# A change to a kernel

A Trainium2 kernel in Tile for eight cores. Each change is traced through the code before it is run; then its result is given, and at the end why.

## The inputs

From the reference program:

~~~python
D_MODEL = 1024
BATCH = 1
SEQ = 512
DEPTH = 1
N_BRANCH = 4
BRANCH_WIDTH = 512
EPS = 1e-6
Q_BLOCK = 128
GM_GROUPS = 4
GM_CHUNK = 128
GM_GROUP_DIM = BRANCH_WIDTH // GM_GROUPS
DSA_HEADS = 4
DSA_HEAD_DIM = BRANCH_WIDTH // DSA_HEADS
DSA_LATENT = 128
IDX_HEADS = 4
IDX_DIM = 64
TOPK_MAX = 256
CONV_WIDTH = 3
FOX_HEADS = 4
FOX_HEAD_DIM = BRANCH_WIDTH // FOX_HEADS
W = BRANCH_WIDTH
IN_SPLITS = (
    W, W, W,
    W, DSA_LATENT, IDX_HEADS * IDX_DIM, IDX_DIM, IDX_HEADS, W,
    W, W, W, W,
    W, W, W, FOX_HEADS, W,
    N_BRANCH * D_MODEL,
)
IN_WIDTH = sum(IN_SPLITS)
kernel_name = "hybrid_parallel_gated_mixers"
_drawn_inputs = setup_float32
def setup_float32(seed: int = 0) -> dict:
    key = jax.random.key(0)
    ks = jax.random.split(key, 16)
    f32 = jnp.float32
    nrm = lambda k, shp, sc: jax.random.normal(k, shp, f32) * sc
    return {
        'x': nrm(ks[0], (BATCH, SEQ, D_MODEL), 1.0),
        'norm_g': 1.0 + nrm(ks[1], (DEPTH, D_MODEL), 0.05),
        'w_in': nrm(ks[2], (DEPTH, D_MODEL, IN_WIDTH), D_MODEL ** -0.5),
        'gm_ln_g': 1.0 + nrm(ks[3], (DEPTH, W), 0.05),
        'gm_ln_b': nrm(ks[4], (DEPTH, W), 0.02),
        'gm_w_s': nrm(ks[5], (DEPTH, GM_GROUPS, GM_CHUNK, GM_CHUNK), GM_CHUNK ** -0.5),
        'gm_b_s': 1.0 + nrm(ks[6], (DEPTH, GM_GROUPS, GM_CHUNK), 0.1),
        'dsa_kv_g': 1.0 + nrm(ks[7], (DEPTH, DSA_LATENT), 0.05),
        'dsa_w_uk': nrm(ks[8], (DEPTH, DSA_HEADS, DSA_LATENT, DSA_HEAD_DIM), DSA_LATENT ** -0.5),
        'dsa_w_uv': nrm(ks[9], (DEPTH, DSA_HEADS, DSA_LATENT, DSA_HEAD_DIM), DSA_LATENT ** -0.5),
        'conv_w': nrm(ks[10], (DEPTH, CONV_WIDTH, W), CONV_WIDTH ** -0.5),
        'fox_b_f': jax.random.uniform(ks[11], (DEPTH, FOX_HEADS), f32, minval=1.0, maxval=4.0),
        'w_branch': nrm(ks[12], (DEPTH, N_BRANCH, W, D_MODEL), W ** -0.5),
        'w_out': nrm(ks[13], (DEPTH, D_MODEL, D_MODEL), 0.5 * D_MODEL ** -0.5),
        'final_g': 1.0 + nrm(ks[14], (D_MODEL,), 0.05),
    }
def setup_float32(seed=0):
    import zlib
    import numpy as np
    out = dict(_drawn_inputs(seed))
    spreads = {}
    factors = {'gm_ln_g': 8.0, 'gm_ln_b': 51.332, 'gm_b_s': 3.536, 'dsa_kv_g': 8.0, 'fox_b_f': 29.088}
    for name, (base, spread) in spreads.items():
        noise = np.random.default_rng([zlib.crc32(name.encode()), seed]).standard_normal(out[name].shape)
        drawn = base * np.exp(spread * noise) if base else spread * noise
        out[name] = __import__('jax').numpy.asarray(drawn.astype(out[name].dtype))
    for name, factor in factors.items():
        out[name] = (out[name] * factor).astype(out[name].dtype)
    return out
def setup_inputs():
    return {k: jnp.asarray(v).astype(jnp.bfloat16) for k, v in setup_float32(0).items()}
~~~

## The kernel

This version passes the check below. Parts that the changes do not touch are left out, as marked.

~~~python
from concourse import mybir
import concourse.bass as bass
import numpy as np
from concourse.libnrt import PhysicalAddress, get_dma_mask_from_physical, physical_to_logical_core_id
BF = mybir.dt.bfloat16
F32 = mybir.dt.float32
F32R = mybir.dt.float32r
I16 = mybir.dt.int16
AF = mybir.ActivationFunctionType
ALU = mybir.AluOpType
GROUPS = [list(range(8))]
BIG = 2.0 ** 100
SCALE = 128.0 ** -0.5
NB = 16
def input_shard_spec():
    g = ("core_b", "hbm")
    return {
        "x": (None, ("core_a", "core_b", "hbm"), None),
        "gm_w_s": (None, g, None, None),
        "gm_b_s": (None, g, None),
        "gm_ln_g": (None, g),
        "gm_ln_b": (None, g),
        "fox_b_f": (None, g),
    }
def _chip_cores(arm, node):
    cores = range(arm % 128 // 8 * 8, arm % 128 // 8 * 8 + 8)
    return {physical_to_logical_core_id(k, node) % 8: k for k in cores}
def _positions():
    i = np.arange(128)
    pos = np.zeros((8, 128, 3), np.float32)
    for r in range(8):
        pos[r, :, 0] = 64 * r + i % 64
        for qt in range(2):
            pos[r, :, 1 + qt] = 256 * qt + 64 * (i // 32) + 32 * (r // 4) + i % 32
    return pos
def kernel(tc, ins, outs):
# ... lines 37 to 41 left out
    E = mybir.EngineType
    with tc.sbuf_pool(name="sb", bufs=1) as pool, tc.psum_pool(name="ps", bufs=1) as pp, tc.manual_schedule(
        engines={E.PE, E.Activation, E.DVE, E.Pool, E.SP}
    ):
        def T(name, shape, dt=BF, tag=None, bufs=1):
            if tag is None:
                return pool.tile(shape, dt, name=name)
            return pool.tile(shape, dt, name=name, tag=tag, bufs=bufs)
        def F2(name, shape=(128, 512)):
            return T(name, list(shape), F32, "f2k", 8)
        def P(name, shape, dt, tag, bufs):
            return pp.tile(list(shape), dt, name=name, tag=tag, bufs=bufs)
        def pj(name, shape=(128, 512), dt=F32):
            return P(name, shape, dt, "pj", 3)
        def at(name, shape=(128, 512), dt=F32):
            return P(name, shape, dt, "at", 2)
        def sm(name, shape=(128, 512), dt=F32):
            return P(name, shape, dt, "sm", 1)
        def br(name, shape=(128, 512), dt=F32):
            return P(name, shape, dt, "br", 2)
        def gate(dst):
            g.memset(dst[(slice(0, 1),) * len(dst.shape)], 0.0)
        def load(dst, src):
            nc.sync.dma_start(out=dst, in_=src)
        x_hr = T("x_hr", [128, 512])
# ... lines 67 to 96 left out
        def wtile(name, n):
            return T(name, [128, 8, n])
        def wload(w, expr, n):
            load(w[:], win[:, :, bass.ds(expr, n)])
# ... lines 101 to 114 left out
        lsx = T("lsx", [128, 8], F32)
# ... lines 116 to 130 left out
        g_r = T("g_r", [128, 8, 4, 64])
# ... lines 132 to 136 left out
        with tc.collective(replica_groups=GROUPS, shared_outs=shared, sems=10) as cc:
            def a2a(i, dst, src):
                cc.remote_dma_broadcast_einops(dst, src, remote_sem=cc.sems[i], rearrange="R p (S f) -> S p R f")
            def recv(i, tile):
                cc.wait_inc(cc.sems[i], 16, acquire=[tile[:]])
# ... lines 142 to 185 left out
            def H(k):
                return hall[k // 4][:, k % 4].rearrange("p r f -> p (r f)")
            c_ps = br("c_ps", (64, 128))
            q_p = at("q_p", (64, 256))
            ki_p = at("ki_p", (64, 68))
            def mm_sp(x, o, c0, n, start, stop):
                for k in range(8):
                    t.matmul(o, lhsT=x[:, k, :], rhs=w_sp[k // 4][:, k % 4, c0:c0 + n], start=start and k == 0, stop=stop and k == 7)
# ... lines 194 to 207 left out
            def q4(ap):
                return ap.rearrange("p (h f) -> p h f", h=4).unsqueeze(2).to_broadcast([64, 4, 2, 64])
            def q5(ap):
                return ap.rearrange("p (h d f) -> p h d f", h=4, d=2)
# ... lines 212 to 216 left out
            v.tensor_tensor(out=tin[:, 192:256], in0=kif[:], in1=tin[:, 128:192], op=ALU.subtract)
            tt_p = sm("tt_p", (128, 10, 64), BF)
            for j in (0, 1):
                t.transpose(tt_p[:, j, :], tin[:, 128 * j:128 * j + 128], identb[0:64, 0:64])
# ... lines 221 to 228 left out
            def mm_kd(k0):
                for k in range(k0, k0 + 4):
                    t.matmul(kd_p[:], lhsT=w_dk[:, k, :], rhs=H(k), start=k == 0, stop=k == 7)
            kdT = T("kdT", [128, 512])
            w_dv = T("w_dv", [128, 8, 129])
            gate(w_dv[:])
            load(w_dv[:, :, 0:128], win[:, :, bass.ds(6084 + h_i * 128, 128)])
            load(w_dv[:, :, 128:129], win[:, :, bass.ds(6596 + h_i, 1)])
            w_av = wtile("w_av", 128)
            wload(w_av, 512 + h_i * 128, 128)
# ... lines 239 to 242 left out
            bff = T("bff", [128, 1])
            load(bff[:], ins["fox_b_f"][0].partition_broadcast(128))
            w_g = [T("w_g%d" % i, [128, 8, 256]) for i in range(2)]
            gws = T("gws", [128, 128])
            load(gws[:], ins["gm_w_s"][0, 0])
            gbs = T("gbs", [1, 128])
            load(gbs[:], ins["gm_b_s"][0])
            lng = T("lng", [128, 128])
            load(lng[:], ins["gm_ln_g"][0].partition_broadcast(128))
            lnb = T("lnb", [128, 128])
            load(lnb[:], ins["gm_ln_b"][0].partition_broadcast(128))
            w_c = wtile("w_c", 256)
            wload(w_g[0], 7112 + pid * 512, 256)
# ... lines 256 to 281 left out
            def HP(k):
                return hp[:, k].rearrange("p r f -> p (r f)")
            cmd = []
            for qt in range(2):
                m = T("cmd%d" % qt, [128, 512])
                v.tensor_scalar(out=m[:], in0=kidx[:], scalar1=pos[:, 1 + qt:2 + qt], scalar2=-BIG, op0=ALU.is_gt, op1=ALU.mult)
                cmd.append(m)
            dots = [at("dots0"), at("dots1")]
            for i in range(2):
                for l in range(2):
# ... lines 292 to 298 left out
            def mm_vd(kb):
                for k in range(8):
                    t.matmul(vd_p[kb // 2][:, kb % 2, :], lhsT=H(k)[:, 128 * kb:128 * kb + 128], rhs=w_dv[:, k, :], start=k == 0, stop=k == 7)
            mm_vd(0)
            sc_p = sm("sc_p")
            for i in range(2):
                t.matmul(sc_p[:], lhsT=wd[i][:], rhs=sw[:, i, :], start=i == 0, stop=i == 1)
# ... lines 306 to 315 left out
            qs = T("qs", [128, 512], I16)
            v.scalar_tensor_tensor(out=qs[:], in0=s0[:], scalar=inv[:], in1=cneg[:], op0=ALU.mult, op1=ALU.add)
            ff = T("ff", [128, 4], F32)
            vd = T("vd", [128, 4, 128])
# ... lines 320 to 322 left out
            R = {}
            queues = {e: [] for e in ("PE", "ACT", "DVE", "POOL", "SP")}
            done = set()
            def op(eng, name, deps=()):
                def reg(fn):
                    queues[eng].append((name, tuple(deps), fn))
                    return fn
                return reg
            def flush():
                while any(queues.values()):
                    moved = False
                    for e in queues:
                        while queues[e] and all(d in done for d in queues[e][0][1]):
                            nm, _, fn = queues[e].pop(0)
                            fn()
                            done.add(nm)
                            moved = True
                    assert moved, {e: q[0][:2] for e, q in queues.items() if q}
            zf = zq_r[:].rearrange("p r b f -> p (r b) f")
            cf = c_r[:].rearrange("p r b f -> p (r b) f")
            gf = g_r[:].rearrange("p r b f -> p (r b f)").rearrange("p (n j f) -> p n j f", n=4, j=8)
            vas = F2("vas", (128, 4, 128))
            st = T("st", [128, 4, 6], F32)
            zst = T("zst", [128, 8, 2, 64])
            gst = T("gst", [128, 8, 4, 64])
            ls, pre = lsx[:, 0:4], lsx[:, 4:8]
            wb = {n: T("wb%d" % n, [128, 4, 1024]) for n in range(4)}
            w_uk = T("w_uk", [128, 4, 128])
            w_uv = T("w_uv", [128, 4, 128])
            cw = T("cw", [128, 3, 4])
            cw12 = T("cw12", [12, 128])
            fg = T("fg", [128, 512])
            w_o = [T("w_o%d" % i, [128, 2, 1024]) for i in range(4)]
            wov = ins["w_out"][0].rearrange("(k p) c -> p k c", p=128)
            def wb_load(n):
                for i in range(2):
                    load(wb[n][:, 2 * i:2 * i + 2, :], ins["w_branch"][0, n].rearrange("(w p) d -> p w d", p=128)[:, 2 * i:2 * i + 2, :])
            @op("SP", "ld1", ["gate1"])
            def _():
                load(w_uk[:], ins["dsa_w_uk"][0].rearrange("h l d -> l h d"))
                load(cw12[:], ins["conv_w"][0].rearrange("j (b p) -> (j b) p", p=128))
                wb_load(3)
            @op("SP", "ld2", ["gate2"])
            def _():
                wb_load(2)
                load(w_uv[:], ins["dsa_w_uv"][0].rearrange("h l d -> l h d"))
                wb_load(0)
            @op("SP", "ld3", ["gate3"])
            def _():
                wb_load(1)
            @op("SP", "ld3b", ["gate3b"])
            def _():
                for i in range(4):
                    load(w_o[i][:], wov[:, 2 * i:2 * i + 2, :])
            @op("SP", "ld4", ["gate4"])
            def _():
                for hf in range(2):
                    load(fg[64 * hf:64 * hf + 64, :], ins["final_g"][512 * hf:512 * hf + 512].partition_broadcast(64))
            def mm8(out_, lhs, rhs):
                for k in range(8):
                    t.matmul(out_, lhsT=lhs(k), rhs=rhs(k), start=k == 0, stop=k == 7)
            @op("PE", "va")
            def _():
                p = R["va"] = pj("va_p", (128, 4, 128))
                for c in range(4):
                    mm8(p[:, c, :], lambda k: H(k)[:, 128 * c:128 * c + 128], lambda k: w_av[:, k, :])
            def pe_proj(name, w, off):
                @op("PE", name)
                def _():
                    p = R[name] = pj(name + "_p")
                    mm8(p[:], lambda k: w[:, k, off:off + 128], H)
            def pe_half(name, w):
                @op("PE", name)
                def _():
                    p = R[name] = pj(name + "_p", (128, 256))
                    mm8(p[:], lambda k: w[:, k, :], HP)
            pe_proj("z0", w_zq, 0)
            pe_proj("z1", w_zq, 128)
            pe_half("qd", w_dq)
            pe_half("ua", w_au)
            @op("PE", "cum", ["lsx"])
            def _():
                p = R["cum"] = sm("cum_p", (128, 4))
                t.matmul(p[:], lhsT=tri, rhs=ls, start=True, stop=False)
                t.matmul(p[:], lhsT=ones_f[:], rhs=pre, start=False, stop=True)
            pe_proj("g0", w_g[0], 0)
            @op("PE", "ck", ["cumb"])
            def _():
                p = R["ck"] = sm("ck_p")
                for kb in range(4):
                    t.matmul(p[:, 128 * kb:128 * kb + 128], lhsT=R["cumb"][:, kb, :], rhs=ident, start=True, stop=True)
            pe_proj("g1", w_g[0], 128)
            @op("PE", "ws", ["ld1"])
            def _():
                p = R["ws"] = br("wsT_p", (128, 140), BF)
                t.transpose(p[:, 0:128], gws[:], identb[:])
                t.transpose(p[:, 128:140], cw12[:], identb[0:12, 0:12])
            pe_proj("c0", w_c, 0)
            pe_proj("c1", w_c, 128)
            @op("PE", "lgd", ["qdT"])
            def _():
                R["lgd"] = []
                for qt in range(2):
                    nk = 256 * (qt + 1)
                    lg = (sm, br)[qt]("lgd%d" % qt, (128, nk))
                    t.matmul(lg[:], lhsT=R["qdT"][:, 128 * qt:128 * qt + 128], rhs=kdT[:, 0:nk], start=True, stop=True)
                    R["lgd"].append(lg)
            @op("PE", "uk", ["ld1"])
            def _():
                p = R["uk"] = pj("ukT_p", (128, 4, 128), BF)
                for i in range(4):
                    t.transpose(p[:, i, :], w_uk[:, i, :], identb[:])
            @op("PE", "cn")
            def _():
                p = R["cn"] = pj("cn_p", (128, 4, 128), BF)
                for i in range(4):
                    t.transpose(p[:, i, :], tall[:, 0, 128 * i:128 * i + 128], identb[:])
            pe_proj("g2", w_g[1], 0)
            @op("PE", "ql", ["ukT", "zq_send"])
            def _():
                p = R["ql"] = pj("ql_p", (128, 4, 64))
                for i in range(4):
                    t.matmul(p[:, i, :], lhsT=R["ukT"][:, i, :], rhs=zf[:, 4 + i, :], start=True, stop=True)
            @op("PE", "lgb", ["qlT"])
            def _():
                R["lgb"] = []
                for j in range(2):
                    lg = at("lgb%d" % j)
                    t.matmul(lg[:], lhsT=R["qlT"][:, 128 * j:128 * j + 128], rhs=tall[:, 0, :], start=True, stop=True)
                    R["lgb"].append(lg)
            @op("PE", "g3a")
            def _():
                R["g3"] = pj("g3_p")
                for k in range(4):
                    t.matmul(R["g3"][:], lhsT=w_g[1][:, k, 128:256], rhs=H(k), start=k == 0, stop=False)
            @op("PE", "g3")
            def _():
                for k in range(4, 8):
                    t.matmul(R["g3"][:], lhsT=w_g[1][:, k, 128:256], rhs=H(k), start=False, stop=k == 7)
            def pe_pt(nm, nk):
                @op("PE", nm + "_pt", [nm + "_e", nm + "_dg"])
                def _():
                    p = R[nm + "_pt"] = pj(nm + "_pt", (128, nk // 128, 128))
                    for kb in range(nk // 128):
                        t.matmul(p[:, kb, :], lhsT=R[nm + "_e"][:, 128 * kb:128 * kb + 128], rhs=R[nm + "_dg"][:], start=True, stop=True)
            def pe_yd(qt):
                @op("PE", "yd%d" % qt, ["d%d_ptb" % qt])
                def _():
                    p = R["yd%d" % qt] = br("yd_p%d" % qt, (128, 128))
                    nb = 2 * (qt + 1)
                    for kb in range(nb):
                        t.matmul(p[:], lhsT=vd[:, kb, :], rhs=R["d%d_ptb" % qt][:, kb, :], start=kb == 0, stop=kb == nb - 1)
            def pe_ol(j):
                @op("PE", "ol%d" % j, ["b%d_ptb" % j])
                def _():
                    p = R["ol%d" % j] = at("ol_p%d" % j, (128, 128))
                    for kb in range(4):
                        t.matmul(p[:], lhsT=R["cnat"][:, kb, :], rhs=R["b%d_ptb" % j][:, kb, :], start=kb == 0, stop=kb == 3)
            def pe_branch(n, y):
                @op("PE", "br%d" % n, [y, "wb%d" % n])
                def _():
                    p = R["br%d" % n] = br("b_p%d" % n, (128, 8, 64))
                    for j in range(8):
                        for w in range(4):
                            t.matmul(p[:, j, :], lhsT=wb[n][:, w, 128 * j:128 * j + 128], rhs=R[y][:, w, :], start=w == 0, stop=w == 3)
            pe_pt("d0", 256)
            pe_pt("d1", 512)
            pe_pt("b0", 512)
            pe_yd(0)
            pe_pt("b1", 512)
            pe_yd(1)
            @op("PE", "mix", ["vn", "wsTp"])
            def _():
                p = R["mix"] = br("mix_p", (128, 4, 64))
                t.matmul(p[:].rearrange("p c f -> p (c f)"), lhsT=ones_r[:], rhs=R["gbsp"][:].rearrange("p c r f -> p (c r f)"), start=True, stop=False)
                for c in range(4):
                    t.matmul(p[:, c, :], lhsT=R["vn"][:, c, :], rhs=R["wsTp"][:].rearrange("p r f -> p (r f)"), start=False, stop=c == 3)
            pe_ol(0)
            pe_ol(1)
            @op("PE", "o", ["ol", "ld2"])
            def _():
                p = R["o"] = at("o_p", (128, 4, 64))
                for i in range(4):
                    t.matmul(p[:, i, :], lhsT=w_uv[:, i, :], rhs=R["ol"][:, 64 * i:64 * i + 64], start=True, stop=True)
            done.update(())
            pe_branch(2, "yc")
            pe_branch(0, "ya")
            pe_branch(3, "yd")
            @op("PE", "br1", ["yb"])
            def _():
                R["br1"] = [br("b_p1%d" % i, (128, 4, 64)) for i in range(2)]
                for j in range(8):
                    for w in range(4):
                        t.matmul(R["br1"][j // 4][:, j % 4, :], lhsT=wb[1][:, w, 128 * j:128 * j + 128], rhs=R["yb"][:, w, :], start=w == 0, stop=w == 3)
            def act_copy(name, dep, mk, src=None):
                @op("ACT", name, [dep])
                def _():
                    d = R[name] = mk()
                    s.copy(out=d[:], in_=(src or (lambda: R[dep][:]))())
            @op("ACT", "vas", ["va"])
            def _():
                s.copy(out=vas[:], in_=R["va"][:])
            @op("ACT", "fl", ["fa"])
            def _():
                fe = T("fe", [128, 4], F32)
                s.activation(out=fe[:], in_=R["fa"][:], func=AF.Exp)
                R["fl"] = T("fl", [128, 4], F32)
                s.activation(out=R["fl"][:], in_=fe[:], func=AF.Ln, bias=1.0)
            def act_z(b):
                @op("ACT", "zst%d" % b, ["z%d" % b])
                def _():
                    s.copy(out=zst[:, :, b, :], in_=R["z%d" % b][:].rearrange("p (r f) -> p r f", r=8))
            def act_g(b):
                @op("ACT", "gst%d" % b, ["g%d" % b])
                def _():
                    s.activation(out=gst[:, :, b, :], in_=R["g%d" % b][:].rearrange("p (r f) -> p r f", r=8), func=AF.Tanh, scale=0.5)
            def act_c(b):
                @op("ACT", "cst%d" % b, ["c%d" % b])
                def _():
                    cv = R["c%d" % b][:].rearrange("p (r f) -> p r f", r=8)
                    s.copy(out=cst[:, :, b, 2:66], in_=cv)
                    s.copy(out=cst[:, 1:8, b, 0:2], in_=cv[:, 0:7, 62:64])
            act_z(0)
            act_z(1)
            act_copy("qdT", "qd", lambda: T("qdT", [128, 256]))
            act_copy("uaT", "ua", lambda: T("uaT", [128, 256]))
            act_copy("cumb", "cum", lambda: F2("cumb", (128, 4, 128)), lambda: R["cum"][:].unsqueeze(2).to_broadcast([128, 4, 128]))
            act_g(0)
            @op("ACT", "cks", ["ck"])
            def _():
                R["cks"] = F2("cks")
                s.mul(R["cks"][:], R["ck"][:], -1.0 / SCALE)
            act_g(1)
            @op("ACT", "vn0", ["nmr"])
            def _():
                R["vn0"] = F2("vn0", (128, 4, 128))
                for c in range(4):
                    s.activation(out=R["vn0"][:, c, :], in_=vas[:, c, :], func=AF.Identity, scale=R["ar"][:, c:c + 1], bias=R["nmr"][:, c:c + 1])
            act_c(0)
            @op("ACT", "zt", ["zq_send"])
            def _():
                z = R["zt"] = T("zt", [128, 16, 64])
                s.activation(out=z[:, 0:4, :], in_=zf[:, 0:4, :], func=AF.Tanh, scale=0.5)
                s.activation(out=z[:, 8:16, :], in_=zf[:, 8:16, :], func=AF.Tanh, scale=0.5)
            act_c(1)
            act_copy("ukT", "uk", lambda: T("ukT", [128, 4, 128]))
            act_copy("cnat", "cn", lambda: T("cnat", [128, 4, 128]))
            def act_exp(nm, nk):
                @op("ACT", nm + "_e", [nm + "_lo"])
                def _():
                    e = R[nm + "_e"] = T(nm + "_e", [128, nk], BF, "ex", 3)
                    z = R[nm + "_z"] = T(nm + "_z", [128, 2], F32)
                    s.activation(out=e[:], in_=R[nm + "_lo"][:], func=AF.Exp, bias=R[nm + "_m"][:, 1:2], scale=SCALE, accum_out=z[:, 0:1])
            act_exp("d0", 256)
            act_exp("d1", 512)
            act_g(2)
            act_copy("qlT", "ql", lambda: T("qlT", [128, 256]), lambda: R["ql"][:].rearrange("p h f -> p (h f)"))
            @op("ACT", "ct", ["c_send"])
            def _():
                R["ct"] = T("ct", [128, 4, 64])
                s.activation(out=R["ct"][:], in_=cf[:, 12:16, 2:66], func=AF.Tanh, scale=0.5)
            def act_pt(nm, nk):
                act_copy(nm + "_ptb", nm + "_pt", lambda: T(nm + "_ptb", [128, nk // 128, 128]))
            def act_yd(qt):
                @op("ACT", "ydT%d" % qt, ["yd%d" % qt])
                def _():
                    if qt == 0:
                        R["ydT"] = T("ydT", [128, 256])
                    s.copy(out=R["ydT"][:, 128 * qt:128 * qt + 128], in_=R["yd%d" % qt][:])
            act_exp("b0", 512)
            act_exp("b1", 512)
# ... lines 594 to 597 left out
            act_yd(1)
            @op("ACT", "ol", ["ol1"])
            def _():
                R["ol"] = T("ol", [128, 256])
                for j in range(2):
                    s.copy(out=R["ol"][:, 128 * j:128 * j + 128], in_=R["ol%d" % j][:])
            qj = T("qj", [128, 512], BF, tag="junk", bufs=1)
            cand = [T("cand%d" % n, [128, 1], F32) for n in range(NB)]
            sj = T("sj", [128, 18], F32)
            cur = [cand0]
            def topk(n):
                @op("DVE", "topk%d" % n)
                def _():
                    e = min(n + 3, 17)
                    v.tensor_scalar(out=qj[:], in0=qs[:], scalar1=cur[0][:], scalar2=None, op0=ALU.is_ge, op1=ALU.add, accum_out=cnts[:, 1 + n:2 + n])
                    v.scalar_tensor_tensor(out=sj[:, 0:e], in0=cnts[:, 0:e], scalar=128.0, in1=steps[:, 0:e], op0=ALU.is_ge, op1=ALU.mult, accum_out=cand[n][:])
                    cur[0] = cand[n]
            topk(0)
            topk(1)
            @op("DVE", "fa")
            def _():
                bffs = T("bffs", [128, 1], F32)
                v.tensor_copy(out=bffs[:], in_=bff[:])
                v.tensor_scalar(out=ff[:], in0=ff[:], scalar1=bffs[:], scalar2=None, op0=ALU.add)
                R["fa"] = T("fa", [128, 4], F32)
                v.scalar_tensor_tensor(out=R["fa"][:], in0=ff[:], scalar=-1.0, in1=ff[:], op0=ALU.mult, op1=ALU.min)
            topk(2)
            @op("DVE", "stats", ["vas"])
            def _():
                for c in range(4):
                    v.bn_stats(out=st[:, c, :], in_=vas[:, c, :])
            topk(3)
            topk(4)
            @op("DVE", "lsx", ["fl"])
            def _():
                v.scalar_tensor_tensor(out=ls, in0=ff[:], scalar=0.0, in1=R["fl"][:], op0=ALU.min, op1=ALU.subtract)
                v.tensor_tensor_scan(out=pre[:, 1:4], data0=ls[:, 0:3], data1=ls[:, 0:3], initial=0.0, op0=ALU.add, op1=ALU.bypass)
            topk(5)
            topk(6)
            topk(7)
            @op("DVE", "av", ["st_send"])
            def _():
                st4 = T("st4", [128, 4, 4, 6], F32)
                v.tensor_copy(out=st4[:].rearrange("p c r x -> p r c x"), in_=st_r[:, bass.ds(vp * 4, 4), :, :])
                mv = R["mv"] = T("mv", [128, 4, 2], F32)
                for c in range(4):
                    v.bn_aggr(out=mv[:, c, :], in_=st4[:, c, :, :].rearrange("p r x -> p (r x)"))
                R["av"] = T("av", [128, 4], F32)
                v.tensor_scalar(out=R["av"][:], in0=mv[:, :, 1], scalar1=1e-6, scalar2=None, op0=ALU.add)
            topk(8)
            topk(9)
            topk(10)
            @op("DVE", "nmr", ["ar"])
            def _():
                R["nmr"] = T("nmr", [128, 4], F32)
                v.scalar_tensor_tensor(out=R["nmr"][:], in0=R["mv"][:, :, 0], scalar=-1.0, in1=R["ar"][:], op0=ALU.mult, op1=ALU.mult)
            topk(11)
            topk(12)
            topk(13)
            topk(14)
            @op("DVE", "wsTp", ["ws"])
            def _():
                v.tensor_copy(out=cw[:].rearrange("p j b -> p (j b)"), in_=R["ws"][:, 128:140])
                wsT = T("wsT", [128, 128])
                v.tensor_tensor(out=wsT[:], in0=R["ws"][:, 0:128], in1=tri, op=ALU.mult)
                R["wsTp"] = T("wsTp", [128, 2, 32])
                R["gbsp"] = T("gbsp", [1, 4, 2, 32])
                def part(src):
                    return src[:].rearrange("p (r a f) -> p r a f", r=2, a=2)[:, :, bass.ds(vp, 1), :].rearrange("p r a f -> p r (a f)")
                v.tensor_copy(out=R["gbsp"][:], in_=part(gbs).unsqueeze(1).to_broadcast([1, 4, 2, 32]))
                v.tensor_copy(out=R["wsTp"][:], in_=part(wsT))
            topk(15)
            eq = T("eq", [128, 512])
            lt = T("lt", [128, 512])
            n1 = T("n1", [128, 2], F32)
            bb = T("bb", [128, 512])
            @op("DVE", "sel1")
            def _():
                thr = cur[0]
                v.tensor_scalar(out=eq[:], in0=qs[:], scalar1=thr[:], scalar2=-BIG, op0=ALU.is_equal, op1=ALU.mult)
                v.tensor_scalar(out=qj[:], in0=qs[:], scalar1=thr[:], scalar2=None, op0=ALU.is_gt, op1=ALU.add, accum_out=n1[:, 0:1])
                R["cumq"] = F2("cumq")
                v.tensor_tensor_scan(out=R["cumq"][:], data0=eq[:], data1=eq[:], initial=0.0, op0=ALU.add, op1=ALU.bypass)
                v.tensor_scalar(out=n1[:, 1:2], in0=n1[:, 0:1], scalar1=-128.0, scalar2=BIG, op0=ALU.add, op1=ALU.mult)
                v.tensor_scalar(out=lt[:], in0=qs[:], scalar1=thr[:], scalar2=-BIG, op0=ALU.is_lt, op1=ALU.mult)
                e2 = T("e2", [128, 512])
                v.scalar_tensor_tensor(out=e2[:], in0=R["cumq"][:], scalar=n1[:, 1:2], in1=eq[:], op0=ALU.is_lt, op1=ALU.mult)
                R["e2"] = e2
            def dve_lo(nm, lgk, idx, nk, bias):
                def fn():
                    lo_ = R[nm + "_lo"] = T(nm + "_lo", [128, nk], F32, "f2k", 8)
                    m = R[nm + "_m"] = T(nm + "_m", [128, 2], F32)
                    v.tensor_tensor_reduce(out=lo_[:], in0=R[lgk][idx][:], in1=bias(), scale=1.0, scalar=-3.0e38, op0=ALU.add, op1=ALU.max, accum_out=m[:, 0:1])
                    v.tensor_scalar(out=m[:, 1:2], in0=m[:, 0:1], scalar1=-SCALE, scalar2=None, op0=ALU.mult)
                return fn
            for qt in range(2):
                op("DVE", "d%d_lo" % qt, ["lgd", "bd"])(dve_lo("d%d" % qt, "lgd", qt, 256 * (qt + 1), lambda qt=qt: R["bd"][qt][:, 0:256 * (qt + 1)]))
            @op("DVE", "bb")
            def _():
                v.tensor_tensor(out=bb[:], in0=lt[:], in1=R["e2"][:], op=ALU.add)
            zs = T("zs", [128, 16, 64])
            @op("DVE", "zs", ["zt"])
            def _():
                zt = R["zt"]
                v.scalar_tensor_tensor(out=zs[:, 0:4, :], in0=zt[:, 0:4, :], scalar=1.0, in1=zf[:, 0:4, :], op0=ALU.add, op1=ALU.mult)
                v.scalar_tensor_tensor(out=zs[:, 8:16, :], in0=zt[:, 8:16, :], scalar=1.0, in1=zf[:, 8:16, :], op0=ALU.add, op1=ALU.mult)
            for j in range(2):
                op("DVE", "b%d_lo" % j, ["lgb"])(dve_lo("b%d" % j, "lgb", j, 512, lambda: bb[:]))
            def dve_dg(nm):
                @op("DVE", nm + "_dg", [nm + "_e"])
                def _():
                    z = R[nm + "_z"]
                    v.reciprocal(out=z[:, 1:2], in_=z[:, 0:1])
                    dg = R[nm + "_dg"] = T(nm + "_dg", [128, 128])
                    v.tensor_scalar(out=dg[:], in0=identb[:], scalar1=z[:, 1:2], scalar2=None, op0=ALU.mult)
            dve_dg("d0")
            @op("DVE", "d0_ptb", ["d0_pt"])
            def _():
                R["d0_ptb"] = T("d0_ptb", [128, 2, 128])
                v.tensor_copy(out=R["d0_ptb"][:], in_=R["d0_pt"][:])
            dve_dg("d1")
            dve_dg("b0")
            dve_dg("b1")
            @op("DVE", "b1_ptb", ["b1_pt"])
            def _():
                R["b1_ptb"] = T("b1_ptb", [128, 4, 128])
                v.tensor_copy(out=R["b1_ptb"][:], in_=R["b1_pt"][:])
            @op("DVE", "conv", ["c_send"])
            def _():
                cy = T("cy", [128, 4, 66])
                v.tensor_tensor(out=cy[:], in0=cf[:, 4:8, :], in1=cf[:, 8:12, :], op=ALU.mult)
                ca = [T("ca%d" % j, [128, 4, 64], F32) for j in range(3)]
                for j in range(3):
                    v.tensor_tensor(out=ca[j][:], in0=cy[:, :, j:j + 64], in1=cw[:, j, :].unsqueeze(2).to_broadcast([128, 4, 64]), op=ALU.mult)
                v.tensor_tensor(out=ca[0][:], in0=ca[0][:], in1=ca[1][:], op=ALU.add)
                v.tensor_tensor(out=ca[0][:], in0=ca[0][:], in1=ca[2][:], op=ALU.add)
                R["conv"] = ca[0]
            @op("DVE", "yc", ["ct"])
            def _():
                czs = T("czs", [128, 4, 64])
                v.scalar_tensor_tensor(out=czs[:], in0=R["ct"][:], scalar=1.0, in1=cf[:, 12:16, 2:66], op0=ALU.add, op1=ALU.mult)
                v.tensor_tensor(out=czs[:], in0=czs[:], in1=cf[:, 0:4, 2:66], op=ALU.mult)
                R["yc"] = T("yc", [128, 4, 64])
                v.tensor_tensor(out=R["yc"][:], in0=czs[:], in1=R["conv"][:], op=ALU.mult)
            @op("DVE", "yaT", ["mix", "uaT"])
            def _():
                R["yaT"] = T("yaT", [128, 256])
                v.tensor_tensor(out=R["yaT"][:], in0=R["mix"][:].rearrange("p c f -> p (c f)"), in1=R["uaT"][:], op=ALU.mult)
            @op("DVE", "yb", ["o"])
            def _():
                R["yb"] = T("yb", [128, 4, 64])
                v.tensor_tensor(out=R["yb"][:], in0=R["o"][:], in1=zs[:, 8:12, :], op=ALU.mult)
            def dve_y(name, yr, z0, dep):
                @op("DVE", name, [dep])
                def _():
                    y = R[name] = T(name, [128, 4, 64])
                    v.tensor_tensor(
                        out=y[:].rearrange("q h (p f) -> q p h f", p=2), in0=yr[:].rearrange("q (p h) f -> q p h f", p=2),
                        in1=zs[:, z0:z0 + 4, :].rearrange("q h (p f) -> q p h f", p=2), op=ALU.mult)
            acc = [None]
            def dve_last():
                @op("DVE", "add1", ["br1", "g_send"])
                def _():
                    R["mT"] = []
                    for i in range(2):
                        o = T("bl%d" % i, [128, 4, 64])
                        v.scalar_tensor_tensor(out=o[:], in0=gf[:, 1, 4 * i:4 * i + 4], scalar=1.0, in1=R["br1"][i][:], op0=ALU.add, op1=ALU.mult)
                        m = T("mT%d" % i, [128, 4, 64])
                        v.tensor_tensor(out=m[:], in0=acc[0][:, 4 * i:4 * i + 4], in1=o[:], op=ALU.add)
                        R["mT"].append(m)
            def dve_add(n):
                @op("DVE", "add%d" % n, ["br%d" % n, "g_send"])
                def _():
                    o = T("bo%d" % n, [128, 8, 64])
                    v.scalar_tensor_tensor(out=o[:], in0=gf[:, n], scalar=1.0, in1=R["br%d" % n][:], op0=ALU.add, op1=ALU.mult)
                    if acc[0] is not None:
                        o2 = T("ba%d" % n, [128, 8, 64])
                        v.tensor_tensor(out=o2[:], in0=acc[0][:], in1=o[:], op=ALU.add)
                        o = o2
                    acc[0] = o
            dve_y("ya", ya_r, 0, "ya_send")
            dve_y("yd", yd_r, 12, "yd_send")
            dve_add(3)
            dve_add(2)
            dve_add(0)
            dve_last()
            def send(name, i, tile, dst, src, dep, gated=None, a2=True):
                @op("POOL", name, dep)
                def _():
                    if a2:
                        a2a(i, dst, src())
                    else:
                        cc.remote_dma_broadcast_einops(dst, src(), remote_sem=cc.sems[i], repeat="R p f -> S p R f")
                    recv(i, tile)
                if gated:
                    @op("POOL", gated[0])
                    def _():
                        gate(gated[1][:])
            send("st_send", 6, st_r, st_r[:].rearrange("p r c x -> p r (c x)"), lambda: st[:].rearrange("p c x -> p (c x)"), ["stats"], ("gate1", w_uk), a2=False)
            send("zq_send", 3, zq_r, zq_r[:].rearrange("p r b f -> p r (b f)"), lambda: zst[:].rearrange("p s b f -> p (s b f)"), ["zst1"], ("gate2", wb[2]))
            @op("POOL", "ar", ["av"])
            def _():
                R["ar"] = T("ar", [128, 4], F32)
                g.tensor_tensor(out=R["ar"][:], in0=R["av"][:], in1=mhalf[:], op=ALU.pow)
            @op("POOL", "bd", ["cks"])
            def _():
                R["bd"] = []
                for qt in range(2):
                    b_ = F2("bd%d" % qt)
                    nk = 256 * (qt + 1)
                    g.tensor_tensor(out=b_[:, 0:nk], in0=R["cks"][:, 0:nk], in1=cmd[qt][:, 0:nk], op=ALU.add)
                    R["bd"].append(b_)
            @op("POOL", "vn", ["vn0"])
            def _():
                R["vn"] = T("vn", [128, 4, 128])
                g.tensor_tensor(out=R["vn0"][:], in0=R["vn0"][:], in1=lng[:].unsqueeze(1).to_broadcast([128, 4, 128]), op=ALU.mult)
                g.tensor_tensor(out=R["vn"][:], in0=R["vn0"][:], in1=lnb[:].unsqueeze(1).to_broadcast([128, 4, 128]), op=ALU.add)
            send("c_send", 4, c_r, c_r[:].rearrange("p r b f -> p r (b f)"), lambda: cst[:].rearrange("p s b f -> p (s b f)"), ["cst1"], ("gate3", wb[1]))
            send("g_send", 5, g_r, g_r[:].rearrange("p r b f -> p r (b f)"), lambda: gst[:].rearrange("p s b f -> p (s b f)"), ["gst3"], ("gate3b", w_o[0]))
            send("yd_send", 8, yd_r, yd_r[:], lambda: R["ydT"][:], ["ydT1"])
            send("ya_send", 7, ya_r, ya_r[:], lambda: R["yaT"][:], ["yaT"], ("gate4", fg))
            done.update(["wb%d" % n for n in range(4)])
            order = {
                "PE": "va z0 z1 cum cn qd ck lgd g0 c0 uk ws c1 d0_pt d1_pt ql lgb g1 yd0 yd1 g2 ua mix g3a b0_pt b1_pt g3 ol0 ol1 br3 o br2 br0 br1",
                "ACT": "fl vas zst0 zst1 cumb cnat qdT cks d0_e gst0 d1_e cst0 ukT cst1 d1_ptb qlT ydT0 ydT1 vn0 gst1 zt b0_e b1_e gst2 uaT ct b0_ptb gst3 ol",
                "DVE": "topk0 fa topk1 topk2 topk3 lsx topk4 stats topk5 topk6 topk7 topk8 d0_lo topk9 topk10 d1_lo d0_dg av topk11 topk12 nmr d1_dg topk13 wsTp topk14 d0_ptb topk15 sel1 bb b0_lo b1_lo zs b0_dg b1_dg yd conv yc yaT b1_ptb add3 yb add2 ya add0 add1",
                "POOL": "st_send gate1 zq_send gate2 bd ar c_send gate3 yd_send vn g_send gate3b ya_send gate4",
            }
            for e, names in order.items():
                by = {q[0]: q for q in queues[e]}
                assert sorted(by) == sorted(names.split()), set(by) ^ set(names.split())
                queues[e] = [by[n] for n in names.split()]
            flush()
            mT = R["mT"]
            f_o = [sm("f_o0", (128, 256)), br("f_o1", (128, 256))]
            for c in range(2):
                for k in range(8):
                    for hf in range(2):
                        t.matmul(f_o[c][64 * hf:64 * hf + 64, :], lhsT=mT[k // 4][:, k % 4, :], rhs=w_o[k // 2][:, k % 2, 512 * hf + 256 * c:512 * hf + 256 * c + 256], start=k == 0, stop=k == 7)
            rs = T("rs", [128, 2], F32)
            rr = [F2("rr%d" % i, (128, 256)) for i in range(2)]
            for i in range(2):
                c = slice(256 * i, 256 * i + 256)
                v.scalar_tensor_tensor(out=rr[i][:], in0=f_o[i][:], scalar=0.25, in1=x_hr[:, c], op0=ALU.mult, op1=ALU.add)
                rj = T("rj%d" % i, [128, 256], BF, "ex", 3)
                s.activation(out=rj[:], in_=rr[i][:], func=AF.Square, accum_out=rs[:, i:i + 1])
            rs_p = at("rs_p", (128, 1))
            for i in range(2):
                t.matmul(rs_p[:], lhsT=i2, rhs=rs[:, i:i + 1], start=i == 0, stop=i == 1)
            rg = [F2("rg%d" % i, (128, 256)) for i in range(2)]
            v.tensor_tensor(out=rg[0][:], in0=rr[0][:], in1=fg[:, 0:256], op=ALU.mult)
            rm = T("rm", [128, 1], F32)
            v.tensor_scalar(out=rm[:], in0=rs_p[:], scalar1=1.0 / 1024, scalar2=1e-6, op0=ALU.mult, op1=ALU.add)
            v.tensor_tensor(out=rg[1][:], in0=rr[1][:], in1=fg[:, 256:512], op=ALU.mult)
            rq = T("rq", [128, 1], F32)
            g.tensor_tensor(out=rq[:], in0=rm[:], in1=mhalf[:, 0:1], op=ALU.pow)
            fin = T("fin", [128, 512])
# ... lines 855 to 874 left out
~~~

## The check

Each version is built for the chip and then run in the instruction-level simulator with its race detector on. The run must end, and the outputs must be finite and agree with the reference within bounds. A version can fail by a data race, a semaphore race, a deadlock, NaN or inf, wrong values, a read of memory that it has not written, or a refusal by the build. The simulator fills memory that was never written with NaN and refuses most reads of bytes that still belong to an earlier tile. Tile gives a tile its slot at its first write; tiles of one tag take their slots in the order in which the code first writes them, while other ready work may be reordered; a deadlock over slots is found when the kernel is built.

## Change 1, to the kernel above

~~~diff
--- before.py
+++ after.py
@@ -370,9 +370,11 @@
             @op("SP", "ld3", ["gate3"])
             def _():
                 wb_load(1)
+                for i in range(2):
+                    load(w_o[i][:], wov[:, 2 * i:2 * i + 2, :])
             @op("SP", "ld3b", ["gate3b"])
             def _():
-                for i in range(4):
+                for i in range(2, 4):
                     load(w_o[i][:], wov[:, 2 * i:2 * i + 2, :])
             @op("SP", "ld4", ["gate4"])
             def _():
@@ -424,7 +426,7 @@
                 R["lgd"] = []
                 for qt in range(2):
                     nk = 256 * (qt + 1)
-                    lg = (sm, br)[qt]("lgd%d" % qt, (128, nk))
+                    lg = (at, br)[qt]("lgd%d" % qt, (128, nk))
                     t.matmul(lg[:], lhsT=R["qdT"][:, 128 * qt:128 * qt + 128], rhs=kdT[:, 0:nk], start=True, stop=True)
                     R["lgd"].append(lg)
             @op("PE", "uk", ["ld1"])
@@ -506,14 +508,14 @@
                     t.matmul(p[:, i, :], lhsT=w_uv[:, i, :], rhs=R["ol"][:, 64 * i:64 * i + 64], start=True, stop=True)
             done.update(())
             pe_branch(2, "yc")
-            pe_branch(0, "ya")
+            pe_branch(1, "yb")
             pe_branch(3, "yd")
-            @op("PE", "br1", ["yb"])
-            def _():
-                R["br1"] = [br("b_p1%d" % i, (128, 4, 64)) for i in range(2)]
+            @op("PE", "br0", ["ya"])
+            def _():
+                R["br0"] = [br("b_p0%d" % i, (128, 4, 64)) for i in range(2)]
                 for j in range(8):
                     for w in range(4):
-                        t.matmul(R["br1"][j // 4][:, j % 4, :], lhsT=wb[1][:, w, 128 * j:128 * j + 128], rhs=R["yb"][:, w, :], start=w == 0, stop=w == 3)
+                        t.matmul(R["br0"][j // 4][:, j % 4, :], lhsT=wb[0][:, w, 128 * j:128 * j + 128], rhs=R["ya"][:, w, :], start=w == 0, stop=w == 3)
             def act_copy(name, dep, mk, src=None):
                 @op("ACT", name, [dep])
                 def _():
@@ -756,12 +758,12 @@
                         in1=zs[:, z0:z0 + 4, :].rearrange("q h (p f) -> q p h f", p=2), op=ALU.mult)
             acc = [None]
             def dve_last():
-                @op("DVE", "add1", ["br1", "g_send"])
+                @op("DVE", "add0", ["br0", "g_send"])
                 def _():
                     R["mT"] = []
                     for i in range(2):
                         o = T("bl%d" % i, [128, 4, 64])
-                        v.scalar_tensor_tensor(out=o[:], in0=gf[:, 1, 4 * i:4 * i + 4], scalar=1.0, in1=R["br1"][i][:], op0=ALU.add, op1=ALU.mult)
+                        v.scalar_tensor_tensor(out=o[:], in0=gf[:, 0, 4 * i:4 * i + 4], scalar=1.0, in1=R["br0"][i][:], op0=ALU.add, op1=ALU.mult)
                         m = T("mT%d" % i, [128, 4, 64])
                         v.tensor_tensor(out=m[:], in0=acc[0][:, 4 * i:4 * i + 4], in1=o[:], op=ALU.add)
                         R["mT"].append(m)
@@ -779,7 +781,7 @@
             dve_y("yd", yd_r, 12, "yd_send")
             dve_add(3)
             dve_add(2)
-            dve_add(0)
+            dve_add(1)
             dve_last()
             def send(name, i, tile, dst, src, dep, gated=None, a2=True):
                 @op("POOL", name, dep)
@@ -813,15 +815,15 @@
                 g.tensor_tensor(out=R["vn0"][:], in0=R["vn0"][:], in1=lng[:].unsqueeze(1).to_broadcast([128, 4, 128]), op=ALU.mult)
                 g.tensor_tensor(out=R["vn"][:], in0=R["vn0"][:], in1=lnb[:].unsqueeze(1).to_broadcast([128, 4, 128]), op=ALU.add)
             send("c_send", 4, c_r, c_r[:].rearrange("p r b f -> p r (b f)"), lambda: cst[:].rearrange("p s b f -> p (s b f)"), ["cst1"], ("gate3", wb[1]))
-            send("g_send", 5, g_r, g_r[:].rearrange("p r b f -> p r (b f)"), lambda: gst[:].rearrange("p s b f -> p (s b f)"), ["gst3"], ("gate3b", w_o[0]))
+            send("g_send", 5, g_r, g_r[:].rearrange("p r b f -> p r (b f)"), lambda: gst[:].rearrange("p s b f -> p (s b f)"), ["gst3"], ("gate3b", w_o[2]))
             send("yd_send", 8, yd_r, yd_r[:], lambda: R["ydT"][:], ["ydT1"])
             send("ya_send", 7, ya_r, ya_r[:], lambda: R["yaT"][:], ["yaT"], ("gate4", fg))
             done.update(["wb%d" % n for n in range(4)])
             order = {
-                "PE": "va z0 z1 cum cn qd ck lgd g0 c0 uk ws c1 d0_pt d1_pt ql lgb g1 yd0 yd1 g2 ua mix g3a b0_pt b1_pt g3 ol0 ol1 br3 o br2 br0 br1",
-                "ACT": "fl vas zst0 zst1 cumb cnat qdT cks d0_e gst0 d1_e cst0 ukT cst1 d1_ptb qlT ydT0 ydT1 vn0 gst1 zt b0_e b1_e gst2 uaT ct b0_ptb gst3 ol",
-                "DVE": "topk0 fa topk1 topk2 topk3 lsx topk4 stats topk5 topk6 topk7 topk8 d0_lo topk9 topk10 d1_lo d0_dg av topk11 topk12 nmr d1_dg topk13 wsTp topk14 d0_ptb topk15 sel1 bb b0_lo b1_lo zs b0_dg b1_dg yd conv yc yaT b1_ptb add3 yb add2 ya add0 add1",
-                "POOL": "st_send gate1 zq_send gate2 bd ar c_send gate3 yd_send vn g_send gate3b ya_send gate4",
+                "PE": "va z0 cum qd ck lgd z1 cn g0 c0 d0_pt uk ws d1_pt c1 ql yd0 yd1 lgb g1 ua g2 mix g3a b0_pt b1_pt g3 ol0 ol1 br3 o br2 br1 br0",
+                "ACT": "fl vas cumb zst0 qdT cks d0_e zst1 d1_e cnat gst0 cst0 ukT d1_ptb vn0 cst1 qlT ydT0 ydT1 zt gst1 uaT b0_e b1_e gst2 b0_ptb ct gst3 ol",
+                "DVE": "fa topk0 topk1 topk2 lsx topk3 stats topk4 topk5 topk6 d0_lo topk7 topk8 d1_lo topk9 d0_dg topk10 d1_dg av topk11 topk12 d0_ptb nmr topk13 wsTp topk14 topk15 sel1 bb b0_lo b1_lo yd zs b0_dg b1_dg conv b1_ptb yc yaT add3 yb add2 add1 ya add0",
+                "POOL": "st_send gate1 bd zq_send gate2 ar c_send gate3 yd_send vn g_send gate3b ya_send gate4",
             }
             for e, names in order.items():
                 by = {q[0]: q for q in queues[e]}
~~~

### Trace

1. The diff, hunk by hunk.
 - `ld3` also loads `w_o[0]` and `w_o[1]`; `ld3b` keeps `w_o[2]` and `w_o[3]`.
 - `lgd0` moves from PSUM tag `sm` (1 slot) to `at` (2 slots); `lgd1` stays in `br`.
 - Branch 1 becomes a whole `[128, 8, 64]` tile through `pe_branch(1, "yb")`; branch 0 becomes the split last one, `b_p00` and `b_p01`, in tag `br`.
 - `dve_last` becomes `add0`, reading `gf[:, 0, ...]` and `R["br0"][i]`; `dve_add(1)` replaces `dve_add(0)`.
 - `gate3b` clears one element of `w_o[2]` instead of `w_o[0]`.
 - The `order` strings are rearranged on PE, ACT, DVE and POOL.

2. Weights. Does any load of `w_o` start with nothing holding it? `load(w_o[0])` follows `wb_load(1)` inside `ld3`, whose first load overwrites the element that `gate(wb[1])` set, so SP holds there. `w_o[0]` and `w_o[1]` have no earlier writer, and the final matmuls read all of `w_o[k // 2]` for k = 0..7, written as i = 0, 1 in `ld3` and i = 2, 3 in `ld3b`. All four tiles have a loader before the first read, and Tile adds the RAW wait. Closed.

3. Branch swap. `br0` reads `wb[0]` and `R["ya"]`, both halves j // 4 = 0 and 1, j % 4 = 0..3; `add0` multiplies by `gf[:, 0, 4 * i:4 * i + 4]`. `br1` reads `wb[1]` and `R["yb"]`, and `add1` uses `gf[:, 1]`. The sum runs add3, add2, add1, then `add0`, which takes `acc[0]` of shape `[128, 8, 64]`. Indices agree, and the sum holds the same four terms.

4. Names. The assertion `sorted(by) == sorted(names.split())` needs each set unchanged. PE has the same ops, with `z1`, `cn`, `d0_pt`, `d1_pt`, `lgb`, `g1`, `ua`, `g2`, `br1`, `br0` moved. DVE still has 16 topk ops and `add0` to `add3`. ACT and POOL are permutations too. The assertion passes.

5. Does `flush` stall? POOL now reads `st_send gate1 bd zq_send gate2 ar c_send`. `bd` needs `cks`, which needs `ck`, `cumb`, `cum`, `lsx`, `fl`, `fa`; none waits on `zq_send`. `ar` needs `av`, and DVE reaches `av` after `d1_dg`, which needs `d1_e`, `d1_lo`, `lgd` and `bd`. `vn0` sits before `cst1` on ACT and needs `nmr`, which needs `ar`; `ar` needs only `av` and the preceding `zq_send` (`zst1`, earlier on ACT). `c_send` then follows `cst1`. `yd_send` needs `ydT1`, so `yd1`, so `d1_ptb`; all come before `zt` on ACT. `b0_lo` needs `lgb`, which needs `qlT`. The tail `o`, `yb`, `br1`, `add1`, `ya`, `br0`, `add0` also resolves. No stall.

6. Slots of `pj` (3). First writes: va, z0, qd, z1, cn, g0, c0, d0_pt, uk, d1_pt, c1, ql, g1, ua, g2, g3, b0_pt, b1_pt. z1 needs va's reader `vas`; cn needs `zst0`; g0 needs `qdT`; c0 needs `zst1`; d0_pt needs `cnat`. Could `cnat` wait on d0_pt? It follows `d1_e`, which needs `d1_lo`, and that stands before every reader of d0_pt. c1 needs `d0_ptb`, which follows `d1_dg`, or `ukT`, which follows `cst0`; ua needs `cst1`; g3 needs `gst1`; b1_pt needs `gst2`, which follows `b1_e`. No cycle.

7. Slots of `at` and `br`. `lgd0` in `at` is released by `d0_lo`, before `lgb0` and `lgb1` are wanted; the dots tiles' readers are partly in omitted lines, ahead of the topk loop that depends on them. In `br`, `b_p00` and `b_p01` want the slots of br2 and br1; `add2` and `add1` come before `ya`, and br0 itself needs `ya`. Each bank is 2 KiB, and `lgd0` needs 256 × 4 = 1 KiB. Closed.

8. DVE order around `yd`. Old text: `b0_lo b1_lo zs b0_dg b1_dg yd`. New text: `b0_lo b1_lo yd zs b0_dg`. What does `yd` read? `dve_y("yd", yd_r, 12, "yd_send")` has `in1=zs[:, z0:z0 + 4, :]` with z0 = 12, so columns 12..15 of `zs`. Who writes them? Only op `zs`: `out=zs[:, 8:16, :]`. The tile is made by `zs = T("zs", [128, 16, 64])`, its own name with one buffer, and nothing else shown writes it.

9. Could something still put `zs` first? The deps of `yd` are `[dep]` = `["yd_send"]`; `zs` is not among them. `flush` pops only `queues[e][0]`, so on DVE the function of `yd` runs before that of `zs`. The read is thus issued to Tile before any write of `zs` exists, and dependencies are taken from access history: the later write becomes a WAR successor of the read. Nor can another engine help, since `zt` fills a different tile, `R["zt"]`. So `yd` reads 4 × 64 bf16 per partition that were never written. This holds on every run.

10. Does any earlier moved read have the same trouble? `conv` uses `cw`, written in `wsTp`, which stays earlier; `yc` uses `R["conv"]`, and conv stays ahead. `yaT` needs `mix` and `uaT` by dep. `sel1`, `bb`, `b0_lo` keep their order. `mix` reads `R["gbsp"]`, set in `wsTp`, its dep. `yb` reads `zs[:, 8:12]` after `zs`. Only `yd` is affected.

11. Weighing. Weights, branch swap, flush and slots close. The inverted pair `yd zs` is certain, on all eight cores. If the bytes were let through they would be NaN and reach `br3`, but the read itself comes first. The forecast is that the version fails on a read of memory never written, in the multiply of `yd` by `zs[:, 12:16, :]`.

Verdict before the run: it reads memory that it has not written, or goes out of bounds (chance of passing: 3 in 100).

### Result

The version read memory that it had not written, or went out of bounds.

~~~text
concourse.bass_interp.WorkerFailure: Worker process crashed during simulation: 2 (exit code 1), 4 (exit code 1), 5 (exit code 1), 7 (exit code 1), 8 (exit code 1)
Worker 2 raised RuntimeError: Attempt to read data for sbuf tensor zs_472 (id: 126) accessed memory that's uninitialized
(The other workers' errors are in this exception's `raised`, and on stderr.)
~~~

## Trying a fix

Steps 8 and 9 found this fault. The message's `zs_472` (id: 126) is `zs`, whose columns 12 to 15 `yd` reads before op `zs` writes them. Worker 2 raised this error; those of crashed workers 4, 5, 7 and 8 are not printed.

~~~diff
--- before.py
+++ after.py
@@ -823,5 +823,5 @@
                 "PE": "va z0 cum qd ck lgd z1 cn g0 c0 d0_pt uk ws d1_pt c1 ql yd0 yd1 lgb g1 ua g2 mix g3a b0_pt b1_pt g3 ol0 ol1 br3 o br2 br1 br0",
                 "ACT": "fl vas cumb zst0 qdT cks d0_e zst1 d1_e cnat gst0 cst0 ukT d1_ptb vn0 cst1 qlT ydT0 ydT1 zt gst1 uaT b0_e b1_e gst2 b0_ptb ct gst3 ol",
-                "DVE": "fa topk0 topk1 topk2 lsx topk3 stats topk4 topk5 topk6 d0_lo topk7 topk8 d1_lo topk9 d0_dg topk10 d1_dg av topk11 topk12 d0_ptb nmr topk13 wsTp topk14 topk15 sel1 bb b0_lo b1_lo yd zs b0_dg b1_dg conv b1_ptb yc yaT add3 yb add2 add1 ya add0",
+                "DVE": "fa topk0 topk1 topk2 lsx topk3 stats topk4 topk5 topk6 d0_lo topk7 topk8 d1_lo topk9 d0_dg topk10 d1_dg av topk11 topk12 d0_ptb nmr topk13 wsTp topk14 topk15 sel1 bb b0_lo b1_lo zs yd b0_dg b1_dg conv b1_ptb yc yaT add3 yb add2 add1 ya add0",
                 "POOL": "st_send gate1 bd zq_send gate2 ar c_send gate3 yd_send vn g_send gate3b ya_send gate4",
             }
~~~

With `zs` ahead of `yd`, both multiplies in `zs` are recorded as writers before the read of columns 12 to 15. `zs` needs only `zt`, which ACT runs after `ydT1` and before `b0_e`, so `yd_send` and every peer's send still come free. The names and the slot orders stay the same. What remains is a fault in the later tail, which the crash may have hidden; the printed dependencies show none. Chance of passing: 90 in 100.

The patched version passed the check.

The run confirms that with `zs yd` in the `DVE` string every read of `zs` has its producer, and that no second fault was hidden; the patched version was not run on a chip. The patch cures the fault. It gives up only the place of `yd` ahead of `zs`; the change's other moves stay. `yd` after `b1_dg`, where the first kernel has it, is another place the declared dependencies allow.

## Why change 1 failed

The rule comes from the code and the message: a read orders itself only behind writes already issued, and `flush` pops only the head of each queue, so the `DVE` string decides which of the two is traced first. In the original kernel the same `yd` code was protected solely by its later place in that string.

The output on a chip would be at fault too. The program multiplies by whatever those SBUF bytes hold, `br3` consumes the product, and branch 3 is wrong. What those bytes hold there is not known, since no chip run is shown.

The trace in hindsight. The deciding steps 8 and 9 hold: they found the inverted pair, the single writer of entries 12 to 15, and the missing dependency on `zs`. The recount holds: 4 × 64 = 256 bf16 values per partition, and the `pj` slot predecessors in step 6 match three slots over the listed first writes.

The result settles the tile and the kind of failure. The message lists five crashed workers; step 11's eight cores follow from the single shared program, not from the message. The patched version keeps the new weight loads, the branch swap, the `lgd0` tag and the other queue orders, so the doubts closed in steps 2 to 7 stay closed there. Step 7 rested partly on left-out lines for the readers of the dots tiles.

To carry over. When a hand-written issue order is rearranged, list every tile that each moved op reads or writes and confirm that each read still has its writer traced earlier, because an op's declared dependencies may omit a producer that only its place on the same queue had supplied.
